# A change to a kernel

A Trainium2 kernel in raw Bass. Each change is traced through the code before it is run; then its result is given, and at the end why.

## The inputs

From the reference program:

~~~python
D_MODEL = 1024
BATCH = 1
SEQ = 2048
DEPTH = 1
CHUNK = 64
Q_BLOCK = 128
MIX_WIDTH = D_MODEL
DIFF_WIDTH = MIX_WIDTH // 2
HGRN_WIDTH = MIX_WIDTH - DIFF_WIDTH
DIFF_HEAD_DIM = 64
DIFF_HEADS = DIFF_WIDTH // (2 * DIFF_HEAD_DIM)
HGRN_EXPAND = 128
HGRN_HEADS = HGRN_WIDTH // HGRN_EXPAND
HGRN_DK = HGRN_EXPAND
HGRN_DV = HGRN_WIDTH // HGRN_HEADS
D_FF = ((8 * D_MODEL + 3 * 256 - 1) // (3 * 256)) * 256
NORM_EPS = 1e-6
IN_WIDTHS = (
    2 * DIFF_HEADS * DIFF_HEAD_DIM,
    2 * DIFF_HEADS * DIFF_HEAD_DIM,
    DIFF_HEADS * 2 * DIFF_HEAD_DIM,
    HGRN_HEADS * HGRN_DK,
    HGRN_HEADS * HGRN_DK,
    HGRN_HEADS * HGRN_DV,
    HGRN_HEADS * HGRN_DV,
)
D_IN = sum(IN_WIDTHS)
SPLIT_POINTS = tuple(int(v) for v in np.cumsum(IN_WIDTHS)[:-1])
kernel_name = "hymba_diffattn_hgrn2_trunk"
_drawn_inputs = setup_inputs
def setup_inputs(seed: int = 0) -> dict:
    key = jax.random.key(seed)
    ks = jax.random.split(key, 17)
    def normal(k, shape, scale):
        return jax.random.normal(k, shape, jnp.float32) * scale
    return {
        "x": normal(ks[0], (BATCH, SEQ, D_MODEL), 1.0),
        "attn_norm_g": 1.0 + normal(ks[1], (DEPTH, D_MODEL), 0.02),
        "w_in": normal(ks[2], (DEPTH, D_MODEL, D_IN), D_MODEL ** -0.5),
        "q_norm_g": 1.0 + normal(ks[3], (DEPTH, DIFF_HEAD_DIM), 0.02),
        "k_norm_g": 1.0 + normal(ks[4], (DEPTH, DIFF_HEAD_DIM), 0.02),
        "lambda_q1": normal(ks[5], (DEPTH, DIFF_HEAD_DIM), 0.1),
        "lambda_k1": normal(ks[6], (DEPTH, DIFF_HEAD_DIM), 0.1),
        "lambda_q2": normal(ks[7], (DEPTH, DIFF_HEAD_DIM), 0.1),
        "lambda_k2": normal(ks[8], (DEPTH, DIFF_HEAD_DIM), 0.1),
        "subln_g": 1.0 + normal(ks[9], (DEPTH, 2 * DIFF_HEAD_DIM), 0.02),
        "lower_bounds": normal(ks[10], (DEPTH, HGRN_HEADS * HGRN_DK), 0.1),
        "hgrn_norm_g": 1.0 + normal(ks[11], (DEPTH, HGRN_DV), 0.02),
        "w_out": normal(ks[12], (DEPTH, MIX_WIDTH, D_MODEL), MIX_WIDTH ** -0.5),
        "ffn_norm_g": 1.0 + normal(ks[13], (DEPTH, D_MODEL), 0.02),
        "w_gate": normal(ks[14], (DEPTH, D_MODEL, D_FF), D_MODEL ** -0.5),
        "w_up": normal(ks[15], (DEPTH, D_MODEL, D_FF), D_MODEL ** -0.5),
        "w_down": normal(ks[16], (DEPTH, D_FF, D_MODEL), D_FF ** -0.5),
    }
def setup_inputs(seed=0):
    import zlib
    import numpy as np
    out = dict(_drawn_inputs(seed))
    spreads = {}
    factors = {'q_norm_g': 4.432,
     'k_norm_g': 5.52,
     'lambda_q1': 8.0,
     'lambda_k2': 2.952,
     'subln_g': 4.934,
     'hgrn_norm_g': 6.869,
     'ffn_norm_g': 4.325}
    for name, (base, spread) in spreads.items():
        noise = np.random.default_rng([zlib.crc32(name.encode()), seed]).standard_normal(out[name].shape)
        drawn = base * np.exp(spread * noise) if base else spread * noise
        out[name] = __import__('jax').numpy.asarray(drawn.astype(out[name].dtype))
    for name, factor in factors.items():
        out[name] = (out[name] * factor).astype(out[name].dtype)
    return out
~~~

## The kernel

This version passes the check below. Parts that the changes do not touch are left out, as marked.

~~~python
import math
from contextlib import ExitStack
import concourse.bass as bass
from concourse import mybir
P = 128
D = 1024
SEQ = 2048
DH = 64
HEADS = 4
W = 512
D_FF = 2816
EPS = 1e-6
# ... lines 13 to 15 left out
BLOCKS = SEQ // TB
SUB = TB // P
HGRN_LEVELS = P.bit_length() - 1
GRID = 32
# ... lines 20 to 51 left out
    def sb(self, name, shape, dt=F32):
        gap = -Alloc.used % LINE
        if gap and math.prod(shape[1:]) * 4 >= LINE:
            self.place(f"{name}_gap", [P, gap // 4], F32)
        return self.place(name, shape, dt)
# ... lines 57 to 60 left out
def make_constants(nc, ident, pair_sel, ones, eps):
    with ExitStack() as ctx:
# ... lines 63 to 73 left out
        def _(dve):
            nc.vector.memset(pair_sel[:], 0.0).then_inc(pair_zeroed, 1)
            nc.vector.memset(ones[:], 1.0)
            nc.vector.memset(eps[:], EPS)
# ... lines 78 to 81 left out
def make_level_masks(nc, pool, masks, work, made):
# ... lines 83 to 85 left out
    for m in range(LOW_LEVELS):
# ... lines 87 to 91 left out
        for base, sign, end in ((0, 1, 0), (j - 1, -1, 1)):
            pool.wait_ge(made, steps + end + 1)
# ... lines 94 to 189 left out
def project(nc, x, attn_g, w_in, q_g, k_g, ident, pair_sel, eps, out, masks, early, lambdas, subln_g, hgrn_g, w_out,
# ... lines 191 to 194 left out
    UNITS = 2 * len(ORDER)
    TOTAL = BLOCKS * UNITS
# ... lines 197 to 205 left out
    with ExitStack() as ctx:
# ... lines 207 to 288 left out
        def _(sp):
# ... lines 290 to 345 left out
            for n in range(TOTAL):
                b, u = divmod(n, UNITS)
                if n + 2 < TOTAL:
# ... lines 349 to 387 left out
        def _(act):
# ... lines 389 to 395 left out
            def square_x(nb, t):
# ... lines 397 to 401 left out
                nc.scalar.activation(junk[:], x_tok[:, t, :], ACT.Square, accum_out=x_sumsq[:, t:t + 1]).then_inc(squares_made, 1)
            def root_x(nb, tiles):
                act.wait_ge(squares_made, nb * SUB + tiles.stop)
                nc.scalar.activation(x_rms[:, tiles], x_sumsq[:, tiles], ACT.Sqrt, bias=eps[:], scale=1.0 / D).then_inc(x_rms_made, 1)
            def first_h_high(half, s):
                act.wait_ge(first_turned, half * KS + s // 2 * 2 + 2)
                src = first_banks[half][s // 2][:, s % 2 * 2 * P:(s % 2 + 1) * 2 * P]
                nc.scalar.activation(h_hi[0][:, s, half * 2 * P:(half + 1) * 2 * P], src, ACT.Copy,
                                     scale=g_col[:, s:s + 1]).then_inc(first_hi_made, 1)
            def h_high(nb, s):
                act.wait_ge(slab_turned, (nb - 1) * KS + s + 1)
                nc.scalar.activation(h_hi[nb % 2][:, s, :], turned[s % 2][:], ACT.Copy, scale=g_col[:, s:s + 1]).then_inc(h_hi_made, 1)
            def norm_high(gi):
# ... lines 415 to 419 left out
                for t in range(SUB):
                    act.wait_ge(norm_turned, T + t + 1)
                    dst = stage[gi % 2][0][:, :, t * P:(t + 1) * P].bitcast(F32R)
                    nc.scalar.activation(dst, qk_turned[t % 2][:].rearrange("p (c n) -> p c n", n=P), ACT.Copy,
                                         scale=gain).then_inc(norm_hi_made, 1)
            def finish(gi):
                first, second = stage[gi % 2]
                if kind(gi) in (Q, K):
                    T = QK_GROUPS.index(gi) * SUB
                    for t in range(SUB):
# ... lines 430 to 432 left out
                        nc.scalar.activation(qk_sq[t % 2][:], prod[t][:], ACT.Square).then_inc(sq_made, 1)
                        act.wait_ge(sums_made, T + t + 1)
                        nc.scalar.activation(qk_rms[:, t, :], qk_sumsq[:, t, :], ACT.Sqrt, bias=eps[:], scale=1.0 / DH).then_inc(rms_made, 1)
# ... lines 436 to 438 left out
                for t in range(SUB):
# ... lines 440 to 442 left out
                    elif kind(gi) == HF:
                        nc.scalar.activation(first[:, t, :], prod[t][:], ACT.Sigmoid)
                        nc.scalar.activation(second[:, t, :], prod[t][:], ACT.Sigmoid, scale=-1.0).then_inc(tile_read, 1)
                    else:
                        nc.scalar.activation(first[:, t, :], prod[t][:], ACT.Copy).then_inc(tile_read, 1)
# ... lines 448 to 450 left out
            nc.scalar.activation(warm[:], eps[:], ACT.Sqrt)
# ... lines 452 to 463 left out
            for n in range(TOTAL):
                b, u = divmod(n, UNITS)
                gi = n // 2
                if n + 1 < TOTAL:
# ... lines 468 to 480 left out
        def _(dve):
# ... lines 482 to 514 left out
            def finish(gi):
                first, second = stage[gi % 2]
# ... lines 517 to 531 left out
                elif kind(gi) in (HQ, HG):
                    H = HANDED.index(gi) * SUB
                    for t in range(SUB):
                        dve.wait_ge(act_part, H + t + 1)
                        nc.vector.tensor_tensor(first[:, t, :], prod[t][:], second[:, t, :], ALU.mult).then_inc(tile_read, 1)
# ... lines 537 to 549 left out
            for n in range(TOTAL):
                b, u = divmod(n, UNITS)
                gi = n // 2
                if n + 1 < TOTAL:
# ... lines 554 to 566 left out
        def _(pe):
# ... lines 568 to 592 left out
            for n in range(TOTAL):
# ... lines 594 to 631 left out
def mix_tokens(nc, mid, ident, eps, mask, mix, early, out_operands, first_full, first_full_in, first_b, first_b_in, first_hi, last_stored):
    C = P
    LEVELS = HGRN_LEVELS
    CH = TB // C
    HALF = HEADS // 2
# ... lines 637 to 639 left out
    FILLS = ([("diagonal", h, n) for h in range(2) for n in range(HALF)]
             + [("level", h, m) for m in range(LEVELS) for h in range(2)]
             + [("k", c // 2, c) for c in range(CH)]
             + [(kind, 0, c) for c in range(CH) for kind in ("output", "state")])
    FILL_STEPS = len(FILLS) // 2
    STEPS = SEQ // P
    TOTAL = HEADS * STEPS
    assert HEADS == BLOCKS and FILL_STEPS < STEPS
    RING = 4
    RUN_BANKS = 2
    GROUP = 512 // P
    SPARE = RING - 1
    SPARE_FILLS = 2 * GROUP
    WT = 4
# ... lines 654 to 660 stand in the diff
    def groups_of(s):
        return s % STEPS // GROUP + 1
    def behind(s):
        return 1 if groups_of(s) == 3 else 2
    def tiles_in(s, g):
        return min(GROUP, s % STEPS + 1 - g * GROUP)
    runs, at = {}, 0
    for s in range(TOTAL):
        banks = SPARE if s % STEPS < GROUP else RING
        if s % STEPS == GROUP:
            at = SPARE - 1
        for m in range(2):
            runs[s, m], key, left = [], 0, (s % STEPS + 1) * P
            while left:
# ... lines 675 to 680 left out
    for s in range(TOTAL):
# ... lines 682 to 688 left out
        freed[s, m, r] = max([last_in.get(x, -1) for x in mine]) + 1
        last_in.update({x: n for x in mine})
    spare_free = [max([0] + [RUN_AT[s, m, r] + 1 for (s, m, r) in RUN_AT if s < h * STEPS
                             and runs[s, m][r][0] <= SPARE < runs[s, m][r][0] + -(-runs[s, m][r][2] // 512)])
                  for h in range(HEADS)]
    first_spare = {h: min((s, m, r) for (s, m, r) in RUN_AT if s >= h * STEPS
                          and runs[s, m][r][0] + -(-runs[s, m][r][2] // 512) > SPARE) for h in range(HEADS)}
    def combines_early(s):
        return 1 <= s < TOTAL and EARLY_STEPS[0] <= s % STEPS < EARLY_STEPS[1]
    MAX_RUNS = max(len(rs) for rs in runs.values())
    assert all(len(runs[s, 0]) == len(runs[s, 1]) for s in range(TOTAL))
    def runs_through(s, m):
        return RUN_AT[s, m, len(runs[s, m]) - 1] + 1
    def partial_runs(s, m):
# ... lines 703 to 709 stand in the diff
    def order_of(h):
        return LAST_CHUNKS if h == HEADS - 1 else range(CHUNKS)
    def chunk_number(h, c):
        return h * CHUNKS + order_of(h).index(c)
    def chunks_at(s):
        h, j = divmod(s, STEPS)
# ... lines 716 to 724 stand in the diff
        if 1 <= s <= TOTAL:
            for g in range(groups_of(s - 1)):
                SLOT["w", s - 1, g] = len(SLOT)
                WEIGH[s - 1, g] = len(WEIGH)
        for h, c in chunks_at(s):
            SLOT["f", h, c] = len(SLOT)
    with ExitStack() as ctx:
        a = Alloc(nc, ctx, "att")
        q_hl = [early.q_hl, a.sb("q_hl1", [P, 2, TB], F32R)]
        q_lh = [early.q_lh, a.sb("q_lh1", [P, 2, TB], F32R)]
        k_first = [early.k, a.sb("k_first1", [P, 2, TB], F32R)]
        k_rest = a.sb("k_rest", [P, 2, SEQ - TB], F32R)
        v = [early.v, a.sb("v1", [P, STEPS, P])[:]]
        early_rows = a.sb("early_rows", [P, P // 2], F32R)
        late_keys = a.sb("late_keys", [P, P // 2], F32R)
        lams = early.lams
        lam_dots = a.sb("lam_dots", [P, 2])
        lam_exps = a.sb("lam_exps", [P, 2])
        neg_lam = a.sb("neg_lam", [P, 1])
        g_col = early.g_col
        expo = [a.sb(f"expo{b}", [P, 2, SEQ]) for b in range(2)]
        neg_max = a.sb("neg_max", [P, 2, 2])
        run_neg_max = a.sb("run_neg_max", [P, 2, 2, MAX_RUNS])
        row_sum = a.sb("row_sum", [P, 2, 2, MAX_RUNS])
        total = a.sb("total", [P, 2, 2])
        inv = a.sb("inv", [P, 2, 2])
        ratio = a.sb("ratio", [P, 2])
# ... lines 752 to 760 stand in the diff
        out_bank = a.bank("out")
        r = Alloc(nc, ctx, "rec")
        rq, rk, rf = early.rows(0), early.rows(1), early.rf
        rv, rgate = (r.sb(n, [P, CH, W]) for n in ("v", "gate"))
        whole = [None] + [r.sb(f"whole{m}", [P, HEADS * TB >> m]) for m in range(1, LEVELS + 1)]
        rscore = r.sb("score", [P, HEADS, CH, C])
        k_tok = r.sb("k_tok", [P, CH, HEADS, C])
        state = r.sb("state", [P, HEADS, C])
        ro = r.sb("o", [P, CH, W])
        ro_sq = r.sb("o_sq", [P, W])
        ro_sumsq = r.sb("o_sumsq", [P, CH, HEADS])
        ro_rms = r.sb("o_rms", [P, CH * HEADS])
        ro_rrms = r.sb("o_rrms", [P, CH * HEADS])
        rg_col = early.rg_col
# ... lines 775 to 796 left out
        o_squared = a.sem("o_squared")
        o_rms_made = a.sem("o_rms_made")
# ... lines 799 to 822 left out
        def staged_at(h, c):
# ... lines 824 to 826 left out
            m, at = divmod(n - h * CHUNKS, TURNS)
            return expo[TOTAL % 2][:, m, at * 512:(at + 1) * 512]
# ... lines 829 to 843 left out
        def _(sp):
# ... lines 845 to 869 left out
            for h in range(HEADS):
# ... lines 871 to 889 left out
                if h:
                    for c in range(TURNS, CHUNKS):
# ... lines 892 to 908 left out
            for c in LAST_CHUNKS:
                store(HEADS - 1, c)
                if c == 0:
                    sp.wait_ge(fill_done, filled(HEADS - 1, len(FILLS) - 1))
                    for b in range(STAGES):
                        sp.wait_ge(stored[b], 16 * len(range(b, (HEADS - 1) * CHUNKS, STAGES)))
# ... lines 915 to 965 left out
        def _(act):
            def exponentiate(s, m):
                b = s % 2
                for n, (bank, key, width) in enumerate(runs[s, m]):
                    act.wait_ge(max_made, 2 * s + m + 1)
                    nc.scalar.activation(expo[b][:, m, key:key + width], ring[:, bank * 512:bank * 512 + width], ACT.Exp,
                                         bias=neg_max[:, b, m:m + 1], accum_out=row_sum[:, b, m, n:n + 1]).then_inc(exp_made, 1)
# ... lines 973 to 979 left out
            def take_chunk(h, c):
                slot, n = SLOT["f", h, c], chunk_number(h, c)
                act.wait_ge(slot_turned, slot + 1)
                if h == HEADS - 1:
                    act.wait_ge(slot_turned, SLOT["w", TOTAL - 2, groups_of(TOTAL - 2) - 1] + 1)
                elif n >= STAGES:
                    act.wait_ge(stored[n % STAGES], 16 * (n // STAGES))
                col = g_col if c < TURNS else rg_col
                nc.scalar.activation(staged_at(h, c), turned[slot % 2][:], ACT.Copy, scale=col[:]).then_inc(slot_taken, 1)
                act.wait_ge(slot_taken, slot + 1)
                act.sem_inc(staged, 1)
            def read_output(s):
                h, j = divmod(s, STEPS)
                act.wait_ge(group_used, WEIGH[s, groups_of(s) - 1] + 1)
                nc.scalar.activation(o_all[h % 2][:, j, :], out_bank[:, 0:P], ACT.Copy, scale=inv[:, s % 2, 0:1]).then_inc(o_read, 1)
# ... lines 995 to 1001 stand in the diff
                    return
                act.wait_ge(fill_done, filled(h, n))
                if kind == "k":
                    nc.scalar.activation(k_tok[:, c].rearrange("p h n -> p (h n)"), fill_bank[:], ACT.Copy).then_inc(fill_read, 1)
                    return
                if h * CH + c:
                    act.wait_ge(r_summed, h * CH + c)
# ... lines 1009 to 1017 stand in the diff
                take_row_roots(h, 0, rows)
            def normalise(h, c):
                if c < TURNS:
                    act.wait_ge(o_rrms_made, h + 1)
                    for t in range(c * GROUP, (c + 1) * GROUP):
                        nc.scalar.activation(o_all[h % 2][:, t, :], o_all[h % 2][:, t, :], ACT.Copy, scale=o_rrms[:, t:t + 1]).then_inc(o_normed, 1)
                else:
                    act.wait_ge(r_rrms_made, h + 1)
                    act.wait_ge(r_gated, h + 1)
                    head = c - TURNS
                    for t in range(CH):
                        part = ro[:, t, head * C:(head + 1) * C]
                        at = t * HEADS + head
                        nc.scalar.activation(part, part, ACT.Copy, scale=ro_rrms[:, at:at + 1]).then_inc(r_scaled, 1)
            act.wait_ge(chain, 2)
            nc.scalar.activation(lam_exps[:], lam_dots[:], ACT.Exp).then_inc(lam_exp_made, 1)
            for s in range(TOTAL + 2):
# ... lines 1035 to 1052 stand in the diff
                        read_fill(h, 2 * j + 1)
                for g in groups[2:]:
# ... lines 1055 to 1060 stand in the diff
                if s == TOTAL + 1:
                    take_row_roots(HEADS - 1, EARLY_ROWS, STEPS)
# ... lines 1063 to 1069 stand in the diff
                b = s % 2
                n_runs, final = len(runs[s, m]), neg_max[:, b, m:m + 1]
                for n, (bank, key, width) in enumerate(runs[s, m]):
                    dve.wait_ge(scored, RUN_AT[s, m, n] + 1)
                    dst = run_neg_max[:, b, m, n:n + 1] if n_runs > 1 else final
                    last = nc.vector.tensor_reduce(dst, ring[:, bank * 512:bank * 512 + width], AX.X, ALU.max, negate=True)
                    if n_runs > 1:
                        last.then_inc(run_max, 1)
                if n_runs > 1:
                    dve.wait_ge(run_max, partial_runs(s, m))
                    last = nc.vector.tensor_reduce(final, run_neg_max[:, b, m, 0:n_runs], AX.X, ALU.min)
                last.then_inc(max_made, 1)
            def combine(s):
                b, n_runs = s % 2, len(runs[s, 0])
                dve.wait_ge(exp_made, runs_through(s, 1))
# ... lines 1085 to 1126 left out
            def invert_roots(h, rows):
                dve.wait_ge(r_rms_made, h + 1)
                nc.vector.reciprocal(ro_rrms[:], ro_rms[:]).then_inc(r_rrms_made, 1)
                dve.wait_ge(o_rms_made, h + 1)
                nc.vector.reciprocal(o_rrms[:, 0:rows], o_rms[:, 0:rows]).then_inc(o_rrms_made, 1)
            def invert_last_roots():
                dve.wait_ge(o_rms_made, HEADS + 1)
                nc.vector.reciprocal(o_rrms[:, EARLY_ROWS:], o_rms[:, EARLY_ROWS:]).then_inc(o_rrms_made, 1)
            def normalise_late(c):
                h = HEADS - 1
                if c < TURNS:
                    dve.wait_ge(o_rrms_made, HEADS + (c == TURNS - 1))
                    dve.wait_ge(o_squared, h * STEPS + (c + 1) * GROUP)
                    for t in range(c * GROUP, (c + 1) * GROUP):
                        nc.vector.tensor_scalar(o_all[h % 2][:, t, :], o_all[h % 2][:, t, :], o_rrms[:, t:t + 1], None,
                                                ALU.mult).then_inc(late_scaled, 1)
                else:
                    dve.wait_ge(r_rrms_made, HEADS)
                    dve.wait_ge(r_gated, HEADS)
                    head = c - TURNS
                    for t in range(CH):
                        part = ro[:, t, head * C:(head + 1) * C]
                        at = t * HEADS + head
# ... lines 1150 to 1158 left out
            for n in range(2):
                nc.vector.tensor_tensor_reduce(out=lams[:, 2 * n, :], in0=lams[:, 2 * n, :], in1=lams[:, 2 * n + 1, :], scale=1.0,
                                               scalar=0.0, op0=ALU.mult, op1=ALU.add, accum_out=lam_dots[:, n:n + 1]).then_inc(chain, 1)
            nc.vector.tensor_scalar(g_col[:], g_col[:], 1.0 - LAM_INIT, None, ALU.mult).then_inc(chain, 1)
            dve.wait_ge(lam_exp_made, 1)
            nc.vector.tensor_tensor(neg_lam[:], lam_exps[:, 1:2], lam_exps[:, 0:1], ALU.subtract).then_inc(chain, 1)
            dve.wait_ge(chain, 4)
            nc.vector.tensor_scalar(neg_lam[:], neg_lam[:], -LAM_INIT, None, ALU.add).then_inc(chain, 1)
            dve.wait_ge(chain, 5)
            nc.vector.memset(state[:], 0.0).then_inc(state_made, HEADS - 1)
            dve.wait_ge(scores_cleared, 1)
            for s in range(TOTAL + 2):
                h, j = divmod(s, STEPS)
                live = s < TOTAL
                fills = live and j < FILL_STEPS
                early = combines_early(s)
                if early:
# ... lines 1176 to 1181 stand in the diff
                    read_fill(h, 2 * j)
                if live:
# ... lines 1184 to 1193 stand in the diff
                    dve.wait_ge(first_hi_made, 1)
                    nc.vector.tensor_tensor(first_b[0], first_b[0].bitcast(F32), first_hi.bitcast(F32), ALU.subtract)
                if s == TOTAL + 1:
                    invert_last_roots()
                    normalise_late(LATE_CHUNKS[-1])
            dve.wait_ge(first_full_in, 64)
            nc.vector.tensor_tensor(first_full[:, AT_S1], first_full[:, AT_A21], first_full[:, AT_A22], ALU.add).then_inc(first_summed, 1)
            dve.wait_ge(first_summed, 1)
            nc.vector.tensor_tensor(first_full[:, AT_S2], first_full[:, AT_S1], first_full[:, AT_A11], ALU.subtract)
        @block.tensor
        def _(pe):
            def score(s, m):
                j = s % STEPS
                q, b = slice(j % GROUP * P, (j % GROUP + 1) * P), s // GROUP % 2
# ... lines 1208 to 1234 left out
            def weigh(s, g):
                h, j = divmod(s, STEPS)
                pe.wait_ge(slot_taken, SLOT["w", s, g] + 1)
                if g == 0 and s:
                    pe.wait_ge(o_read, s)
                    pe.wait_ge(o_squared, s)
# ... lines 1241 to 1244 left out
            def turn_chunk(h, c):
                slot = SLOT["f", h, c]
                if h == HEADS - 1 and c in LATE_CHUNKS:
                    pe.wait_ge(late_scaled, GROUP * (LATE_CHUNKS.index(c) + 1))
# ... lines 1249 to 1253 left out
                for t in range(GROUP):
                    src = o_all[h % 2][:, c * GROUP + t, :] if c < TURNS else ro[:, t, (c - TURNS) * C:(c - TURNS + 1) * C]
                    last = pe.transpose(turned[slot % 2][:, t * P:(t + 1) * P], src, ident[:])
                last.then_inc(slot_turned, 1)
            def fill(h, n):
# ... lines 1259 to 1265 left out
                if kind == "diagonal":
                    head = side * HALF + at
                    for at in range(0, TB, GRID):
                        tok, rows = slice(at, at + GRID), slice(at % C, at % C + GRID)
                        last = pe.matmul(out[rows, tok], rk[:, head, tok], rq[:, head, tok], start=True, stop=True, tile_position=(0, rows.start))
                elif kind == "level":
# ... lines 1272 to 1274 left out
                    for hc in range(HC):
                        head, c = side * HALF + hc // CH, hc % CH
                        j = 1 << at
                        if at >= LOW_LEVELS:
                            for n in range(C // (2 * j)):
                                first = 2 * j * n
                                last = pe.matmul(out[first:first + j, hc * RUN + n * j:hc * RUN + (n + 1) * j], rk[:, head, c * C + first:c * C + first + j],
                                                 rq[:, head, c * C + first + j:c * C + first + 2 * j], start=True, stop=True)
                            continue
                        for n in range(C // GRID):
                            first = c * C + n * GRID
                            queries = rq[:, head, first:first + GRID].rearrange("p (n s j) -> p n s j", s=2, j=j)[:, :, 1, :]
                            dst = out[n * GRID:(n + 1) * GRID, hc * RUN + n * GRID // 2:hc * RUN + (n + 1) * GRID // 2]
                            last = pe.matmul(dst.rearrange("p (n j) -> p n j", j=j), rk[:, head, first:first + GRID], queries,
                                             start=True, stop=True, tile_position=(0, n * GRID))
                elif kind == "k":
# ... lines 1291 to 1293 left out
                    for head in range(HEADS):
                        last = pe.transpose(fill_bank[:, head * C:(head + 1) * C], rk[:, head, at * C:(at + 1) * C], ident[:])
                elif kind == "output":
# ... lines 1297 to 1300 left out
                    for head in range(HEADS):
                        mine = slice(head * C, (head + 1) * C)
                        pe.matmul(fill_bank[:, mine], rscore[:, head, at], rv[:, at, mine], start=True, stop=False)
                        last = pe.matmul(fill_bank[:, mine], rq[:, head, at * C:(at + 1) * C], state[:, head, :], start=False, stop=True)
                else:
                    for head in range(HEADS):
                        mine = slice(head * C, (head + 1) * C)
                        last = pe.matmul(fill_bank[:, mine], k_tok[:, at, head, :], rv[:, at, mine], start=True, stop=True)
                last.then_inc(fill_done, 1)
            pe.wait_ge(masks_made, 4)
            for s in range(TOTAL + 2):
                h, j = divmod(s, STEPS)
                live = s < TOTAL
                groups = range(groups_of(s - 1)) if 1 <= s <= TOTAL else ()
                fills = live and j < FILL_STEPS
                if live:
# ... lines 1317 to 1336 left out
                if live:
# ... lines 1338 to 1343 left out
                if j == 1 and live:
# ... lines 1345 to 1350 left out
                for head, c in chunks_at(s):
                    turn_chunk(head, c)
def feed(nc, x, mix, ffn_g, w_gate, w_up, ident, eps, x_mid, out_operands, operands, ff, first_full, first_full_in,
         first_b, first_b_in, first_hi, mix_stored, ahead, w_down):
    PAIRS = FS // 2
    OUT_GROUPS = SEQ // P // 2
    PER_HALF = 2 * PAIRS
    GROUPS = OUT_GROUPS + 2 * PER_HALF
    STARTS = (0, OUT_GROUPS, OUT_GROUPS + PER_HALF)
    ENDS = (*STARTS[1:], GROUPS)
    PER_TURN = OUT_GROUPS // 2
# ... lines 1362 to 1365 left out
    with ExitStack() as ctx:
# ... lines 1367 to 1377 left out
        sumsq = a.sb("sumsq", [P, 2 * OUT_GROUPS])
        rms = a.sb("rms", [P, 2 * OUT_GROUPS])
        rrms = a.sb("rrms", [P, 2 * OUT_GROUPS])
# ... lines 1381 to 1421 left out
        def opens_set(g):
            return g in STARTS
        def closes_set(g):
            return g + 1 in ENDS[:-1]
        def is_up(g):
            return g >= OUT_GROUPS and g % 2 == 1
        def ups_before(g):
            return max(0, g - OUT_GROUPS) // 2
        def place_of(g):
            return 1 if is_up(g) else 0
        def last_in_place(g):
            return g - 2 if g > OUT_GROUPS else g - 1
# ... lines 1434 to 1443 left out
        def turns(g):
            return g - 1 if 0 < g <= OUT_GROUPS else None
        def turned_after(g):
            return (2, 3) if g < OUT_GROUPS else (3, 4)
# ... lines 1448 to 1451 left out
        def _(sp):
            def load_a(g):
                if g >= 2:
                    sp.wait_ge(a_lo_made, 3 * (g - 1))
                if g < OUT_GROUPS:
                    load_quadrants(sp, mix, g, full[g % 2], full_in[g % 2])
                else:
                    load_quadrants(sp, (w_gate, w_up)[g % 2], (g - OUT_GROUPS) % PER_HALF // 2, full[g % 2], full_in[g % 2])
# ... lines 1460 to 1485 left out
            def store_t(p, first, end):
                for n in range(first, end):
# ... lines 1488 to 1490 left out
            def ff_place(g, at):
                half, q = divmod(g - OUT_GROUPS, PER_HALF)
# ... lines 1493 to 1498 left out
            def store_sums(g):
                sp.wait_ge(ff_summed, 4 * (ups_before(g) + 1))
                store_ff_sums(sp, ff, g - OUT_GROUPS, ahead)
# ... lines 1502 to 1507 left out
            for g in range(GROUPS):
                p = turns(g)
                for pos in range(OPERANDS):
                    if closes_set(g) and pos:
                        load_b(set_of(g) + 1, pos)
                    if pos == 0:
                        if p is not None:
                            store_x(p)
                        if turns(g - 1) is not None:
                            store_t(turns(g - 1), 2, 4)
                        if p is None and g + 2 < GROUPS and not closes_set(g):
                            load_a(g + 2)
                        if g > OUT_GROUPS and is_up(g - 1):
# ... lines 1521 to 1523 left out
                    if pos == 1 and p is not None:
                        if g < OUT_GROUPS:
# ... lines 1526 to 1528 left out
                    if pos == (4 if g < OUT_GROUPS else 5) and p is not None:
                        store_quads(p)
                    if pos == (5 if g < OUT_GROUPS else 6) and p is not None:
# ... lines 1532 to 1541 left out
                    if pos == 5 and is_up(g):
                        store(g, TILE21)
                if is_up(g):
# ... lines 1545 to 1549 left out
        def _(pool):
# ... lines 1551 to 1558 left out
                nc.gpsimd.tensor_tensor(t3[:], b22, b12, ALU.subtract).then_inc(t_made, 1)
                pool.wait_ge(t_made, 4 * p + 1)
                nc.gpsimd.tensor_tensor(b12, b12, b11, ALU.subtract).then_inc(t_made, 1)
                pool.wait_ge(t_made, 4 * p + 2)
                pool.wait_ge(quads_stored, 16 * 3 * (p + 1))
                nc.gpsimd.tensor_tensor(b22, b22, b12, ALU.subtract).then_inc(t_made, 1)
                pool.wait_ge(t_made, 4 * p + 3)
                nc.gpsimd.tensor_tensor(b21, b22, b21, ALU.subtract).then_inc(t_made, 1)
            def ff_sums(g):
                done = 4 * ups_before(g)
                pool.wait_ge(used, 4 * (g + 1))
                if done:
                    pool.wait_ge(ff_sums_stored, 16 * done)
                sum_ff(nc, pool, ahead, done)
            f = full[0]
# ... lines 1574 to 1586 stand in the diff
            def high(g, batch):
                first, end, sums, after = ((0, 2, 3, 2), (2, 4, 3, 4), (4, 7, 4, 7))[batch]
                if g:
                    act.wait_ge(sums_made, 4 * (g - 1) + sums)
                    act.wait_ge(prod_done, OPERANDS * (g - 1) + after)
                elif batch:
                    act.wait_ge(first_sums_made, batch)
                nc.scalar.activation(a_hi[:, first:end], full[g % 2][:, first:end], ACT.Copy).then_inc(a_hi_made, 1)
            def high_b(n, i):
                act.wait_ge(b_in[i], 16 * (n + 1))
                nc.scalar.activation(b_hi[i], b_lo[i].bitcast(F32), ACT.Copy).then_inc(b_hi_made, 1)
            def sigmoid(g, tile):
                if tile == TILE11:
                    act.wait_ge(prod_done, OPERANDS * g + 6)
                else:
                    act.wait_ge({TILE12: c12_made, TILE21: c21_made, TILE22: c22_made}[tile], g + 1)
                if g > OUT_GROUPS:
                    act.wait_ge(used, 4 * (g - 1) + tile + 1)
                else:
                    for f in range(2):
                        act.wait_ge(x_stored[f], 16 * OUT_GROUPS)
                    act.wait_ge(h_scaled, 2 * OUT_GROUPS)
                nc.scalar.activation(silu[:, tile, :], result(g, tile), ACT.Sigmoid).then_inc(sigmoid_made, 1)
            def copy_first(g):
                act.wait_ge(prod_done, OPERANDS * g + 1)
                if is_up(g) and g - 2 > OUT_GROUPS:
                    act.wait_ge(stored[TILE21], 16 * ups_before(g))
                    act.wait_ge(ff_summed, 4 * ups_before(g))
                elif is_up(g):
                    act.wait_ge(quads_stored, 16 * 3 * OUT_GROUPS)
                    act.wait_ge(t_stored, 16 * 4 * OUT_GROUPS)
                elif g:
                    act.wait_ge(used, 4 * last_in_place(g) + TILE21 + 1)
                nc.scalar.activation(c21(g), x_bank[g % 2][:], ACT.Copy).then_inc(s1_made, 1)
            def root(p, f, tile):
# ... lines 1622 to 1625 left out
                nc.scalar.activation(h_tok[:, f, :], x_tok[:, f, :], ACT.Square, accum_out=sumsq[:, n:n + 1]).then_inc(squared, 1)
                act.wait_ge(squared, 2 * p + 2 - f)
                nc.scalar.activation(rms[:, n:n + 1], sumsq[:, n:n + 1], ACT.Sqrt, bias=eps[:], scale=1.0 / D).then_inc(rms_made, 1)
            def scale(p, f):
                n = 2 * p + f
                act.wait_ge(rrms_made, 2 * p + 2 - f)
                nc.scalar.activation(h_tok[:, f, :], x_tok[:, f, :], ACT.Copy, scale=rrms[:, n:n + 1]).then_inc(h_scaled, 1)
            def read_slab(p, s):
# ... lines 1634 to 1638 left out
                for k in range(2):
                    slab = k * HALF_SLABS + s
                    nc.scalar.activation(quads[:, k, :, s, :], src[:, k], ACT.Copy, scale=g_col[:, slab:slab + 1]).then_inc(slab_read, 1)
            high(0, 0)
            act.wait_ge(mix_stored, 16 * (2 * HEADS - 1))
            high_b(0, 1)
            high(0, 1)
            high_b(0, 2)
            for g in range(GROUPS):
                p = turns(g)
                for pos in range(OPERANDS):
                    if pos == 0:
                        if p == 0:
                            root(p, 1, TILE22)
# ... lines 1653 to 1665 stand in the diff
                        for i in LATE.get(pos, ()):
                            if g == 0 or i > 3:
                                high_b(set_of(g), i)
                        if pos == 1:
                            high(g, 2)
                    if pos == 2 and not opens_set(g) and g + 1 < GROUPS:
                        high(g + 1, 0)
                    if pos == 4 and not opens_set(g) and g + 1 < GROUPS:
                        high(g + 1, 1)
                    if p is not None and pos - 1 in turned_after(g):
                        s = 2 * turned_after(g).index(pos - 1)
                        read_slab(p, s)
                        read_slab(p, s + 1)
                    if opens_set(g) and pos == 5:
                        high(g + 1, 0)
                    if g >= OUT_GROUPS and not is_up(g):
# ... lines 1682 to 1688 left out
                    if pos == 6 and 0 < g < OUT_GROUPS:
# ... lines 1690 to 1692 left out
                if opens_set(g):
# ... lines 1694 to 1701 left out
        def _(dve):
            def low(g, batch):
                first, end = ((0, 2), (2, 4), (4, 7))[batch]
                dve.wait_ge(a_hi_made, 3 * g + batch + 1)
                nc.vector.tensor_tensor(a_lo[:, first:end], full[g % 2][:, first:end], a_hi[:, first:end].bitcast(F32),
                                        ALU.subtract).then_inc(a_lo_made, 1)
# ... lines 1708 to 1710 left out
            def use(g, tile):
# ... lines 1712 to 1715 left out
                if g < OUT_GROUPS:
# ... lines 1717 to 1720 left out
                elif not is_up(g):
# ... lines 1722 to 1730 left out
            def make_u2(g):
                dve.wait_ge(prod_done, OPERANDS * g + 2)
                dve.wait_ge(s1_made, g + 1)
                if is_up(g) and ups_before(g):
                    dve.wait_ge(ff_sums_stored, 4 * 16 * ups_before(g))
                elif g and not is_up(g):
                    dve.wait_ge(used, 4 * last_in_place(g) + TILE12 + 1)
                nc.vector.tensor_tensor(c12(g), y_bank[:], c21(g), ALU.add).then_inc(u2_made, 1)
            def make_v2(g):
                dve.wait_ge(prod_done, OPERANDS * g + 4)
                if is_up(g) and ups_before(g):
                    dve.wait_ge(stored[TILE22], 16 * ups_before(g))
                    dve.wait_ge(ff_summed, 4 * ups_before(g))
                elif g and not is_up(g):
# ... lines 1745 to 1772 left out
            low(0, 0)
            low_b(0, 1)
            low(0, 1)
            low_b(0, 2)
            for g in range(GROUPS):
                p = turns(g)
                for pos in range(OPERANDS):
                    if pos == 0:
                        if p:
                            invert(p, 1)
                        if g:
                            make_c12(g - 1)
                            if g == 1:
                                use_first()
                                invert(0, 1)
                            use(g - 1, TILE12)
                        if opens_set(g) and g:
                            low_b(set_of(g), 3)
                        if p is not None:
                            invert(p, 0)
                        if not opens_set(g):
# ... lines 1794 to 1799 stand in the diff
                        make_v2(g)
                        make_c21(g)
                    if opens_set(g):
# ... lines 1803 to 1810 stand in the diff
                        low(g + 1, 1)
                    if pos == 5:
                        make_c22(g)
                    if opens_set(g) and pos == 5:
                        low(g + 1, 0)
                    if pos == 5 and g:
                        use(g, TILE21)
                    if pos == 6 and g:
                        use(g, TILE11)
                        use(g, TILE22)
                    if closes_set(g) and pos in EARLY_LOW:
                        low_b(set_of(g) + 1, EARLY_LOW[pos])
                if opens_set(g):
                    low(g + 1, 1)
# ... lines 1825 to 1827 left out
        def _(pe):
# ... lines 1829 to 1843 left out
            for g in range(GROUPS):
                n, p = set_of(g), turns(g)
                banks = (x_bank[g % 2], y_bank, z_bank, v_bank)
                for pos in range(OPERANDS):
# ... lines 1848 to 1851 left out
                    if opens_set(g) and splits_through(n, pos):
# ... lines 1853 to 1873 left out
                    if p is not None and pos in turned_after(g):
# ... lines 1875 to 1877 left out
def down(nc, ff, w_down, x_mid, y, stored, ahead):
# ... lines 1879 to 1882 left out
    STEPS = OPERANDS * PAIRS
# ... lines 1884 to 1891 left out
    assert len(AHEAD) == PAIRS
    with ExitStack() as ctx:
        a = Alloc(nc, ctx, "down")
        w_raw = [*ahead.w_raw, *(a.sb(f"w_raw{b}", [P, 2, D])[:] for b in range(ahead.PLACES, RAWS))]
        w_hi, w_lo = ([[first, *(t[:, k, :] for k in range(SLABS - 1))], [u[:, k, :] for k in range(SLABS)]]
                      for first, t, u in ((ahead.w_hi, a.sb("w_hi0", [P, SLABS - 1, COLS], F32R), a.sb("w_hi1", [P, SLABS, COLS], F32R)),
# ... lines 1898 to 1938 left out
        def out_place(n):
            o, q = divmod(n, PAIRS)
            row, col = ENDS[o]
            first = (2 * q + row) * P
            return slice(first, first + P), (left, right)[col]
# ... lines 1944 to 2023 left out
        def _(act):
# ... lines 2025 to 2039 left out
            def copy_first(q):
                act.wait_ge(tile_done, q + 1)
                nc.scalar.activation(v2[q], prod[q][:], ACT.Copy).then_inc(first_copied, 1)
            for i in range(1, SLABS):
                split_w(i)
            for n in range(STEPS):
                if n + 1 < STEPS:
                    split_f(n + 1)
                if 1 <= n <= PAIRS:
                    copy_first(n - 1)
# ... lines 2050 to 2126 left out
def hybrid_trunk_kernel(nc, x, attn_norm_g, w_in, q_norm_g, k_norm_g, lambda_q1, lambda_k1, lambda_q2, lambda_k2,
# ... lines 2128 to 2141 left out
    with ExitStack() as ctx:
# ... lines 2143 to 2145 left out
        eps = a.sb("eps", [P, 1])
# ... lines 2147 to 2151 left out
        make_constants(nc, ident, pair_sel, ones, eps)
        with ExitStack() as whole:
# ... lines 2154 to 2158 left out
            with ExitStack() as both:
                early = First(Alloc(nc, both, "early"), early_in, shared, lent)
                masks = Alloc(nc, both, "level").sb("masks", [P, LOW_LEVELS + 1, HEADS // 2 * TB // 2], mybir.dt.uint8)
                last_spent = project(nc, x[0], attn_norm_g[0], w_in[0], q_norm_g[0], k_norm_g[0], ident, pair_sel, eps, mid, masks,
# ... lines 2163 to 2165 left out
                mix_tokens(nc, mid, ident, eps, masks, mix, early, out_operands, first_full, first_full_in, first_b, first_b_in,
                           first_hi, last_stored)
            ahead = Ahead(Alloc(nc, whole, "ahead"), ahead_sems, shared, lent)
            feed(nc, x[0], mix, ffn_norm_g[0], w_gate[0], w_up[0], ident, eps, x_mid, out_operands, operands, ff, first_full,
# ... lines 2170 to 2192 left out
~~~

## The check

Each version is built for the chip and then run in the instruction-level simulator with its race detector on. The run must end, and the outputs must be finite and agree with the reference within bounds. A version can fail by a data race, a semaphore race, a deadlock, NaN or inf, wrong values, a read of memory that it has not written, or a refusal by the build. The simulator fills memory that was never written with NaN and refuses most reads of bytes that still belong to an earlier tile.

## Change 1, to the kernel above

~~~diff
--- before.py
+++ after.py
@@ -654,7 +654,9 @@
     STAGES = 3
     CHUNKS = SEQ // 512 + HEADS
     TURNS = SEQ // 512
-    FIRST_CHUNK_STEP = 3
+    FIRST_CHUNK_STEP = 4
+    LAST_CHUNK_STEP = FIRST_CHUNK_STEP + CHUNKS - 2
+    ROOTS_STEP = FIRST_CHUNK_STEP - 2
     EARLY_STEPS = (3, 2 * GROUP + 1)
     PRODUCTS_STEP = 10
     MASKED = -1e30
@@ -703,7 +705,7 @@
         return sum(len(runs[key]) for key in runs if key <= (s, m) and len(runs[key]) > 1)
     LAST_CHUNKS = (0, *range(TURNS, CHUNKS), *range(1, TURNS))
     LATE_CHUNKS = LAST_CHUNKS[2:]
-    LAST_TAKEN = {TOTAL: LAST_CHUNKS[:2], TOTAL + 1: LATE_CHUNKS}
+    LAST_TAKEN = {TOTAL - 1: LAST_CHUNKS[:1], TOTAL: LAST_CHUNKS[1:4], TOTAL + 1: LAST_CHUNKS[4:]}
     LAST_ROOTS = TOTAL - 1
     EARLY_ROWS = STEPS - GROUP
     FIRST_SPLIT = TOTAL - 3
@@ -716,9 +718,8 @@
         if s in LAST_TAKEN:
             return [(HEADS - 1, c) for c in LAST_TAKEN[s]]
         c = j - FIRST_CHUNK_STEP
-        if 0 < h < HEADS and 0 <= c < CHUNKS:
-            assert s not in LAST_TAKEN
-            return [(h - 1, c)]
+        if 0 < h < HEADS and FIRST_CHUNK_STEP <= j <= LAST_CHUNK_STEP:
+            return [(h - 1, c), (h - 1, c + 1)] if j == LAST_CHUNK_STEP else [(h - 1, c)]
         return []
     SLOT, WEIGH = {}, {}
     for s in range(TOTAL + 2):
@@ -752,9 +753,10 @@
         wt = [a.sb(f"wt{b}", [P, 512]) for b in range(WT)]
         o_all = [a.sb(f"o_all{b}", [P, STEPS, P]) for b in range(2)]
         o_sq = a.sb("o_sq", [P, P])
-        o_sumsq = a.sb("o_sumsq", [P, STEPS])
+        o_sumsq = [a.sb(f"o_sumsq{b}", [P, STEPS]) for b in range(2)]
         o_rms = a.sb("o_rms", [P, STEPS])
         o_rrms = a.sb("o_rrms", [P, STEPS])
+        spare_exp = a.sb("spare_exp", [P, 1])
         stage = [a.sb(f"stage{b}", [P, 512]) for b in range(STAGES)]
         ring = ctx.enter_context(nc.psum_tensor("att_ring", [P, RING * 512], F32))
         turned = [a.bank(f"turned{b}") for b in range(2)]
@@ -995,7 +997,7 @@
                 act.wait_ge(o_read, s + 1)
                 if s:
                     act.wait_ge(o_squared, s)
-                nc.scalar.activation(o_sq[:], o_all[h % 2][:, j, :], ACT.Square, accum_out=o_sumsq[:, j:j + 1]).then_inc(o_squared, 1)
+                nc.scalar.activation(o_sq[:], o_all[h % 2][:, j, :], ACT.Square, accum_out=o_sumsq[h % 2][:, j:j + 1]).then_inc(o_squared, 1)
             def read_fill(h, n):
                 kind, _, c = FILLS[n]
                 if kind not in ("k", "output"):
@@ -1009,9 +1011,11 @@
                 nc.scalar.activation(ro_sq[:], fill_bank[:], ACT.Square).then_inc(r_squared, 1)
                 act.wait_ge(r_squared, h * CH + c + 1)
                 nc.scalar.activation(ro[:, c], fill_bank[:], ACT.Copy).then_inc(fill_read, 1)
+            def return_to_exp():
+                nc.scalar.activation(spare_exp[:], eps[:], ACT.Exp)
             def take_row_roots(h, first, end):
                 act.wait_ge(o_squared, h * STEPS + end)
-                nc.scalar.activation(o_rms[:, first:end], o_sumsq[:, first:end], ACT.Sqrt, bias=eps[:], scale=1.0 / P).then_inc(o_rms_made, 1)
+                nc.scalar.activation(o_rms[:, first:end], o_sumsq[h % 2][:, first:end], ACT.Sqrt, bias=eps[:], scale=1.0 / P).then_inc(o_rms_made, 1)
             def take_roots(h, rows):
                 act.wait_ge(r_summed, (h + 1) * CH)
                 nc.scalar.activation(ro_rms[:], ro_sumsq[:].rearrange("p c h -> p (c h)"), ACT.Sqrt, bias=eps[:], scale=1.0 / C).then_inc(r_rms_made, 1)
@@ -1035,18 +1039,22 @@
                 h, j = divmod(s, STEPS)
                 live = s < TOTAL
                 groups = range(groups_of(s - 1)) if 1 <= s <= TOTAL else ()
+                if s == LAST_ROOTS:
+                    take_roots(HEADS - 1, EARLY_ROWS)
+                    return_to_exp()
                 if live:
                     exponentiate(s, 0)
                 if s >= 2 and groups_of(s - 2) > 2:
                     read_output(s - 2)
-                if j == 1 and 0 < h < HEADS:
-                    take_roots(h - 1, STEPS)
                 if s == LAST_ROOTS:
-                    take_roots(HEADS - 1, EARLY_ROWS)
+                    for head, c in chunks_at(s):
+                        normalise(head, c)
                 if live and j < FILL_STEPS:
                     read_fill(h, 2 * j)
                 for g in groups[:2]:
                     take_group(s - 1, g)
+                if s == TOTAL:
+                    nc.scalar.activation(spare_exp[:], eps[:], ACT.Sqrt)
                 if live:
                     exponentiate(s, 1)
                     if j < FILL_STEPS:
@@ -1055,6 +1063,9 @@
                     take_group(s - 1, g)
                 if 0 < len(groups) <= 2:
                     read_output(s - 1)
+                if live and h and j == ROOTS_STEP:
+                    take_roots(h - 1, STEPS)
+                    return_to_exp()
                 if s == FIRST_SPLIT:
                     act.wait_ge(first_b_in[0], 16)
                     nc.scalar.activation(first_hi, first_b[0].bitcast(F32), ACT.Copy).then_inc(first_hi_made, 1)
@@ -1063,7 +1074,8 @@
                 for head, c in chunks_at(s):
                     take_chunk(head, c)
                 for head, c in chunks_at(s + 1) if s < TOTAL else ():
-                    normalise(head, c)
+                    if s + 1 != LAST_ROOTS and (head < HEADS - 1 or c not in LATE_CHUNKS):
+                        normalise(head, c)
         @block.vector
         def _(dve):
             def maximum(s, m):
@@ -1176,6 +1188,8 @@
                     combine(s - 1)
                 if live:
                     maximum(s, 0)
+                if s == LAST_ROOTS:
+                    invert_roots(HEADS - 1, EARLY_ROWS)
                 if 1 <= s <= TOTAL and not early:
                     combine(s - 1)
                 if fills:
@@ -1184,10 +1198,8 @@
                     maximum(s, 1)
                 if fills:
                     read_fill(h, 2 * j + 1)
-                if live and h and j == FIRST_CHUNK_STEP - 2:
+                if live and h and j == ROOTS_STEP + 1:
                     invert_roots(h - 1, STEPS)
-                if s == LAST_ROOTS:
-                    invert_roots(HEADS - 1, EARLY_ROWS)
                 if s == TOTAL:
                     for c in LATE_CHUNKS[:-1]:
                         normalise_late(c)
@@ -1574,13 +1586,16 @@
             nc.gpsimd.tensor_tensor(f[:, AT_S3], f[:, AT_A11], f[:, AT_A21], ALU.subtract).then_inc(first_sums_made, 1)
             nc.gpsimd.tensor_tensor(f[:, AT_S4], f[:, AT_A12], f[:, AT_S2], ALU.subtract).then_inc(first_sums_made, 1)
             for g in range(GROUPS):
+                closed = g > OUT_GROUPS and is_up(g - 1)
                 if opens_set(g):
+                    if closed:
+                        ff_sums(g - 1)
                     pool.wait_ge(b_lo_made, splits_through(set_of(g), OPERANDS - 2))
                 if g + 1 < GROUPS:
                     sums(g + 1)
                 if turns(g) is not None:
                     differences(turns(g))
-                if g > OUT_GROUPS and is_up(g - 1):
+                if closed and not opens_set(g):
                     ff_sums(g - 1)
         @block.scalar
         def _(act):
@@ -1653,13 +1668,16 @@
                         if p is not None:
                             scale(p, 1)
                             root(p, 0, TILE12)
+                            if opens_set(g):
+                                copy_first(g)
                             scale(p, 0)
                         if not opens_set(g):
                             high(g, 2)
                         if is_up(g):
                             sigmoid(g - 1, TILE12)
                     if pos == 1:
-                        copy_first(g)
+                        if not (opens_set(g) and p is not None):
+                            copy_first(g)
                         if g == 1:
                             act.wait_ge(gains_in, 16)
                     if opens_set(g):
@@ -1794,6 +1812,8 @@
                             low(g, 2)
                     if pos == 2:
                         make_u2(g)
+                        if opens_set(g):
+                            low(g, 2)
                     if g == GROUPS - 1 and pos == 4:
                         low_ahead()
                     if pos == 4:
@@ -1803,8 +1823,6 @@
                         for i in LATE.get(pos, ()):
                             if g == 0 or i > 3:
                                 low_b(set_of(g), i)
-                        if pos == 1:
-                            low(g, 2)
                     if pos == 2 and not opens_set(g) and g + 1 < GROUPS:
                         low(g + 1, 0)
                     if pos == 4 and not opens_set(g) and g + 1 < GROUPS:
~~~

### Trace

**Step 1. The hunks in order.**
1. `FIRST_CHUNK_STEP` 3→4; new `LAST_CHUNK_STEP`, `ROOTS_STEP`.
2. `LAST_TAKEN` spreads the last head over steps 63, 64, 65.
3. `chunks_at` gives two chunks at `LAST_CHUNK_STEP`; slot numbers move.
4. `o_sumsq` becomes two `[P, STEPS]` buffers; `spare_exp` `[P, 1]` is added.
5. Square and `take_row_roots` index `o_sumsq[h % 2]`.
6. `return_to_exp` writes `spare_exp` with no increment.
7. ScalarE loop: last roots go to the front of step 63, `normalise` of that step's chunk moves inside it, one Sqrt is added at 64, and other heads' roots go to j = 2.
8. `normalise` ahead gets a filter.
9. VectorE: `invert_roots` moves, for the last head before `combine(62)`.
10. feed, Pool: `ff_sums` comes first when a set opens.
11. feed, ScalarE: `copy_first` goes to pos 0 for an opening g with p.
12. feed, VectorE: `low(g, 2)` goes from pos 1 to pos 2, after `make_u2`.

**Step 2. Constants and chunk lists.** TOTAL = 64, STEPS = 16, GROUP = 4, TURNS = 4, CHUNKS = 8. So `LAST_CHUNK_STEP` = 10 and `ROOTS_STEP` = 2. j = 4 gives chunk 0, j = 7 gives 3, j = 10 gives 6 and 7: each of eight once. `LAST_CHUNKS` = (0,4,5,6,7,1,2,3). Step 63 takes 0, step 64 takes 4,5,6, step 65 takes 7,1,2,3. `LATE_CHUNKS` = (5,6,7,1,2,3). The order equals `chunk_number`, so staging positions 0 to 7 stay in sequence.

**Step 3. Is `ro` read out before the next head overwrites it?** FILLS holds 4+14+4+8 = 30 entries, so FILL_STEPS = 15. Output c is fill 22+2c, at j = 11 to 14. Chunks 6 and 7 are transposed at j = 10, and ScalarE waits `slot_turned, slot + 1` for both in `take_chunk` before it reaches j = 11 and writes `ro[:, 0]`. `ro_sumsq` is read at j = 2, far before fill 22. Both buffers are safe.

**Step 4. Does `o_sumsq` survive until the later roots?** Output 16h-1 has four groups, so it is read at j = 1 of head h. Output 16h is read at j = 1 too, and 16h+1 at j = 2, before the roots. With one buffer these would overwrite columns 0 and 1 of head h-1; with `o_sumsq[h % 2]` they write the other. The roots for h-1 read `(h-1) % 2`, with `o_squared` at least 16h. Head 3 uses buffer 1, whose head 1 values were read at step 34. All printed uses are indexed.

**Step 5. Middle heads: roots, inverse, normalise.** ScalarE makes roots at j = 2 and VectorE inverts at j = 3 after `maximum(s, 1)`. ScalarE ends j = 3 with `normalise(h-1, 0)`, which waits `o_rrms_made, h + 1` under its own head number. By then both exponentiations of that step are issued, so VectorE is not held by it. `o_rms` is rewritten only after normalisation of the previous head waited for the reciprocals. No cycle appears.

**Step 6. Step 63, as a deadlock question.** ScalarE begins with `take_roots(3, 12)`: `r_summed` 16 and `o_squared` 60. `read_output(60)` ran at step 62, so `o_squared` is 61. The last sum belongs to fill 28, at VectorE step 62, which needs ScalarE's step 62 only. VectorE at 63 runs `maximum(63, 0)`, then `invert_roots(3, 12)`, whose roots are already first on ScalarE, then `combine(62)`, whose exponentials were issued at 62. ScalarE then does `exponentiate(63, 0)`, `read_output(61)` and `normalise(3, 0)`, needing `o_rrms_made` 4, which VectorE gives without waiting on this normalise. PE's chunk turn stands last in its step. It all advances. `read_output(61)` writes row 13, not rows 0 to 3.

**Step 7. Staging in `expo[0]` at step 63.** `take_chunk(3, 0)` writes `expo[0]`, which held step 62. Slots for w 62 come before f (3,0) in step 63, and `act.wait_ge(slot_turned, SLOT["w", TOTAL - 2, ...] + 1)` covers PE's reads; those transposes follow `combine(62)`. Step 63 exponentials use `expo[1]`. Closed by that wait.

**Step 8. The last two steps.** At 63 the ahead loop sees (4,5,6) and normalises only 4. At 62 it skips chunk 0, done in step 63; no chunk is normalised twice. At 64, PE waits `late_scaled` 4 and 8 for chunks 5 and 6; VectorE scales (5,6,7,1,2) in that step after `combine(63)`. Chunks 1 and 2 use rows 4 to 11, below EARLY_ROWS = 12. Chunk 3 waits `o_rms_made` 5 through the last inversion, whose roots ScalarE makes at 65 before taking chunks. SP's action after chunk 0 now comes a step earlier; its loads and PE's else branch in `turn_chunk` are left out, so nothing can be shown there.

**Step 9. `spare_exp`: repeated writes without an increment.** The existing code waits before rewriting `o_sq`, so this deserves the question. The writes are at steps 18, 34, 50, 63 and 64. The Trainium skill's PSUM page says ScalarE's queue is strict FIFO. Between the writes of 63 and 64 stand later ScalarE instructions with increments and waits on them, such as `act.wait_ge(o_read, s + 1)` in `read_output(61)` and `act.wait_ge(slot_taken, slot + 1)`. A later completion that has been awaited covers the earlier write. Input `eps` was set in `make_constants`; the output is never read. Growth is 68 bytes plus possible alignment gaps; the total cannot be formed.

**Step 10. `ff_sums` first.** It matters only at the third set's start g. It waits `used, 4 * g`, finished by VectorE's `use(g-1, TILE12)` at pos 0 of g. The visible path to that use does not need `sums(g+1)`, and the earlier `ff_sums_stored` belongs to the previous sums. The sequence of `ff_sums` calls is kept.

**Step 11. `copy_first(8)` at pos 0.** OUT_GROUPS = 8, and only g = 8 opens a set with p = 7. It waits for product 57 and `used` of group 7's TILE21, given at VectorE's group 7, pos 5. `root(7, 0)` precedes it, so VectorE's `invert(7, 0)` is served; `scale(7, 0)` follows, and its transposes come at pos 3 and later. `high(8, 0)` was issued in group 7. The pos 1 condition excludes exactly g = 8, so `s1_made` rises once.

**Step 12. `low(g, 2)` after `make_u2`.** `make_u2(g)` needs products 0 and 1 and `s1_made`. The batch holds operands 4 to 6, unused by those products. SP's `load_a(g+2)` at g = 0 and at the third opening waits `3 * (g + 1)`, thus this `low`. Products 0 and 1 use batches already split and B operands already requested, and `make_u2(g)` for a non-up g waits only `used`, not a store queued behind that load. Overwrite safety still comes through `a_hi_made` and `high`'s `prod_done` wait. The order of `a_lo_made` is unchanged.

**Step 13. Weighing.** No fault follows from the printed lines. The riskiest new access is chunk 0's write into `expo[0]` at step 63, closed by the `slot_turned` wait on w 62. The remaining doubt lies in SP's unseen loads after chunk 0 and unseen slot waits. The forecast is a pass.

Verdict before the run: it passes the check (chance of passing: 80 in 100).

### Result

The version passed the check. It also gave the right result on a Trainium2 chip.

## Why change 1 passed

A near version failed with a data race:

~~~text
RaceCondition: Single-core race (core 0)
READ(att_o_sumsq) without proper synchronization with prior op WRITE(att_o_sumsq) which is Activation instruction #455, but this READ is only synchronized with Activation instructions through #454.
Prior Instruction I-6034 : ACT Activation wait:S[att_o_squared]>=17 out=[dt.float32@att_o_sq_set:[[128, 128], [1, 128]], dt.float32@att_o_sumsq_set+1:[[16, 128], [1, 1]]] in=[dt.float32@att_o_all1_set+128:[[2048, 128], [1, 128]], 0, 1, 0] func=ActivationFunctionType.Square  update:S[att_o_squared]++1
[cut]
~~~

From that version to this one:

~~~diff
--- before.py
+++ after.py
@@ -754,5 +754,5 @@
         o_all = [a.sb(f"o_all{b}", [P, STEPS, P]) for b in range(2)]
         o_sq = a.sb("o_sq", [P, P])
-        o_sumsq = a.sb("o_sumsq", [P, STEPS])
+        o_sumsq = [a.sb(f"o_sumsq{b}", [P, STEPS]) for b in range(2)]
         o_rms = a.sb("o_rms", [P, STEPS])
         o_rrms = a.sb("o_rrms", [P, STEPS])
@@ -998,5 +998,5 @@
                 if s:
                     act.wait_ge(o_squared, s)
-                nc.scalar.activation(o_sq[:], o_all[h % 2][:, j, :], ACT.Square, accum_out=o_sumsq[:, j:j + 1]).then_inc(o_squared, 1)
+                nc.scalar.activation(o_sq[:], o_all[h % 2][:, j, :], ACT.Square, accum_out=o_sumsq[h % 2][:, j:j + 1]).then_inc(o_squared, 1)
             def read_fill(h, n):
                 kind, _, c = FILLS[n]
@@ -1016,5 +1016,5 @@
             def take_row_roots(h, first, end):
                 act.wait_ge(o_squared, h * STEPS + end)
-                nc.scalar.activation(o_rms[:, first:end], o_sumsq[:, first:end], ACT.Sqrt, bias=eps[:], scale=1.0 / P).then_inc(o_rms_made, 1)
+                nc.scalar.activation(o_rms[:, first:end], o_sumsq[h % 2][:, first:end], ACT.Sqrt, bias=eps[:], scale=1.0 / P).then_inc(o_rms_made, 1)
             def take_roots(h, rows):
                 act.wait_ge(r_summed, (h + 1) * CH)
~~~

The easiest break is moving the middle heads' roots to `j == ROOTS_STEP`, j = 2. The loop trace puts output 15 at step 17, output 16 also at step 17 and output 17 at step 18, before `take_roots(h - 1, STEPS)`. Outputs 16 and 17 belong to head 1 and write columns 0 and 1. With one buffer, head 0's roots would read those columns.

`accum_out=o_sumsq[h % 2][:, j:j + 1]` sends head 1's sums to the other buffer, and the root reads `o_sumsq[h % 2][:, first:end]` with head 0's own number. Its `o_squared` wait for 16 then covers every column it reads.

The near version lacks exactly these three edits. Its message names the write of `att_o_sumsq_set+1` from `att_o_all1_set+128`, behind `att_o_squared>=17`: output 17, head 1, column 1. The reader is likely head 0's Sqrt at step 18, which the message does not name. The rule comes from the message: an earlier ScalarE write must be covered by a wait or an explicit drain before ScalarE reads those bytes, and #455 was not. A wait alone would still leave head 1's sums in head 0's roots (not run). The kernel before the change was protected by taking the roots at `j == 1`, before output 16 was read.

The trace in hindsight. Step 4 decided it: it put outputs 16h and 16h+1 before the roots and named the overwritten columns 0 and 1, which the near version's message confirms for column 1. The pass settles, for the simulator, the doubts over step 8's SP loads and the else branch of `turn_chunk`, and over the space that step 9 could not total. Step 8 rested partly on left-out lines. The separate chip run gave the right result.

To carry over. When a read of a per-step buffer moves later in a software pipeline, list which writes of the next round now come before it, and check both that the buffer is split by round and that the awaited count covers every write to the bytes read.
